# A change to a kernel

A Trainium2 kernel in Tile. Each change is traced through the code before it is run; then its result is given, and at the end why.

## The inputs

From the reference program:

~~~python
D_MODEL = 1024
BATCH = 1
SEQ = 256
DEPTH = 2
CTX_LEN = 256
GRID_W = 64
N_HEADS = 8
N_KV_HEADS = 2
KV_GROUP = N_HEADS // N_KV_HEADS
HEAD_DIM = 128
ATTN_WIDTH = N_HEADS * HEAD_DIM
KV_WIDTH = N_KV_HEADS * HEAD_DIM
ROPE_AXIS_DIM = HEAD_DIM // 2
ROPE_THETA = 10000.0
Q_BLOCK = 128
HYENA_WIDTH = D_MODEL // 2
HYENA_PROJ = 3 * HYENA_WIDTH
SHORT_CONV = 3
FILTER_EMB = 33
FILTER_BANDS = (FILTER_EMB - 1) // 2
FILTER_HIDDEN = 64
FILTER_OUT_GAIN = 0.05
DECAY_TARGET = 1e-2
FAST_DECAY_PCT = 0.3
SLOW_DECAY_PCT = 1.5
N_BRANCHES = 2
GATE_WIDTH = N_BRANCHES * D_MODEL
PROJ_WIDTH = ATTN_WIDTH + 2 * KV_WIDTH + HYENA_PROJ + GATE_WIDTH
PROJ_SPLITS = (ATTN_WIDTH, ATTN_WIDTH + KV_WIDTH, ATTN_WIDTH + 2 * KV_WIDTH,
               ATTN_WIDTH + 2 * KV_WIDTH + HYENA_PROJ)
D_FF = (8 * D_MODEL + 3 * 256 - 1) // (3 * 256) * 256
N_MOD = 6
EPS = 1e-6
DEPTH_2 = 1
MEM_LEN = 256
HEAD_DIM_2 = 64
CONV_CH = D_MODEL // 4
ATTN_HEADS = (3 * D_MODEL // 4) // HEAD_DIM_2
def setup_inputs(seed=0):
    out = dict(first_inputs(seed))
    for name, value in second_inputs(seed + 1).items():
        if name != "x":
            out[name + "_2"] = value
    return out
def setup_inputs(seed=0):
    import zlib
    import numpy as np
    out = dict(_drawn_inputs(seed))
    spreads = {}
    factors = {'q_norm': 8.0,
     'k_norm': 8.0,
     'conv_b': 3.909,
     'mix_norm_g_2': 2.735,
     'conv_dw_b_2': 3.619,
     'conv_ln_g_2': 4.065,
     'conv_ln_b_2': 5.256,
     'conv_out_g_2': 4.342,
     'attn_out_g_2': 4.543,
     'xattn_norm_g_2': 8.0,
     'mem_norm_g_2': 8.0,
     'moe_norm_g_2': 2.698,
     'b_group_2': 4.195,
     'b_router_2': 8.0,
     'final_norm_g_2': 2.848}
    for name, (base, spread) in spreads.items():
        noise = np.random.default_rng([zlib.crc32(name.encode()), seed]).standard_normal(out[name].shape)
        drawn = base * np.exp(spread * noise) if base else spread * noise
        out[name] = jnp.asarray(drawn.astype(out[name].dtype))
    for name, factor in factors.items():
        out[name] = (out[name] * factor).astype(out[name].dtype)
    return out
~~~

## The kernel

This version passes the check below. Parts that the changes do not touch are left out, as marked.

~~~python
import collections
import itertools
import numpy as np
import concourse.bass as bass
import concourse.tile as tile
from concourse import mybir
from concourse.bass import ds
F32 = mybir.dt.float32
F32R = mybir.dt.float32r
BF16 = mybir.dt.bfloat16
I32 = mybir.dt.int32
AF = mybir.ActivationFunctionType
OP = mybir.AluOpType
AX = mybir.AxisListType.X
D = 1024
KC = D // 128
# ... lines 17 to 22 left out
NE = 32
# ... lines 24 to 33 left out
def column_parameters(p):
# ... lines 35 to 42 left out
    for l in range(2):
        add(f"b_mod{l}", _cols(p["b_mod"][l]))
# ... lines 45 to 52 left out
    for i, b in enumerate(("filt_b1", "filt_b2", "filt_b3")):
# ... lines 54 to 62 left out
def shape_tables():
# ... lines 64 to 67 left out
    col = (pos % 64).astype(np.float32)
    ang = np.concatenate([row[:, None] * inv, col[:, None] * inv], axis=1).astype(np.float64)
# ... lines 70 to 88 left out
    t["ident"] = np.eye(128, dtype=np.float32)
# ... lines 90 to 105 left out
def host_arrays(p):
    p = {k: np.asarray(v) for k, v in p.items()}
    a = {}
    fm = lambda x: x.reshape(SEQ, D).T.reshape(KC, 128, SEQ)
    a["xT"] = np.ascontiguousarray(np.concatenate([fm(p["x"]), fm(p["ctx"])], axis=2).transpose(1, 0, 2))
    a["cols"], at = column_parameters(p)
    a["w_mod"] = np.stack([np.ascontiguousarray(
        w.reshape(KC, 128, 3, 2, 1024).transpose(2, 0, 3, 1, 4)) for w in p["w_mod"]])
    for n, src in (("w_in", "w_in"), ("w_oa", "w_o_attn"), ("w_oh", "w_o_hyena"), ("w_out", "w_out"),
                   ("w_gu", "w_gate_up"), ("w_dn", "w_down")):
        a[n] = np.stack([_units(w) for w in p[src]])
    a["filt_w1"] = np.concatenate(list(p["filt_w1"]), axis=1)
    a["filt_w23"] = np.zeros((128, 256), np.float32)
    for i, w in enumerate((p["filt_w2"], p["filt_w3"])):
# ... lines 120 to 128 left out
    for n, src in (("w_out2", "w_out_2"), ("w_xq", "w_xq_2"), ("w_xk", "w_xk_2"), ("w_xv", "w_xv_2"),
                   ("w_xo", "w_xo_2")):
        a[n] = _units(p[src][0])
    wr = np.concatenate([p["w_group_2"][0], p["w_router_2"][0]], axis=1)
    a["w_route"] = np.ascontiguousarray(wr.reshape(KC, 128, 36).transpose(1, 0, 2))
# ... lines 134 to 164 left out
class Timer:
# ... lines 166 to 169 left out
    FIX = {"PE": 0.0, "DVE": 0.06, "ACT": 0.1, "POOL": 0.9, "DMA": 0.0}
    PER = {"DVE": 1.04e-3, "ACT": 0.83e-3, "POOL": 2e-3}
    def __init__(self):
        self.free = dict.fromkeys(self.FIX, 0.0)
        self.wrote, self.read = {}, {}
    def issue(self, engine, op, aps, kw):
        outs = [aps[0]] + ([kw["accum_out"]] if kw.get("accum_out") is not None else [])
        ins = aps[1:] + [v for k, v in kw.items() if k != "accum_out" and isinstance(v, bass.AP)]
        size = max(int(np.prod(a.shape[1:])) for a in aps)
        if op == "dma_start":
            engine = "DMA"
            start, cost = max(self.free["DMA"], self.free["PE"]), int(np.prod(aps[0].shape)) * 4 / 360e3
        else:
            start = self.free[engine]
            if engine == "PE":
# ... lines 185 to 187 left out
                if "tile_position" in kw:
# ... lines 189 to 192 left out
        for a in ins:
            t, e = self.wrote.get(a.name, (0.0, engine))
            start = max(start, t + (self.LAG if e != engine else 0.0))
        for a in outs:
            t, e = self.wrote.get(a.name, (0.0, engine))
            if e != engine:
                start = max(start, t + self.LAG)
            t, e = self.read.get(a.name, (0.0, engine))
# ... lines 201 to 203 left out
        self.free[engine] = end
        late = self.LATE if engine == "DMA" else 0.0
        for a in ins:
            if self.read.get(a.name, (0.0, engine))[0] <= end:
# ... lines 208 to 210 left out
    def there(self, x):
# ... lines 212 to 219 left out
        return self.wrote.get(x.name, (0.0, ""))[0] + self.LAG
class Engine:
    def __init__(self, timer, engine, name):
        self.timer, self.engine, self.name = timer, engine, name
    def __getattr__(self, op):
        fn, timer, name = getattr(self.engine, op), self.timer, self.name
        def call(*args, **kw):
            aps = [a for a in args if isinstance(a, bass.AP)]
            if aps:
                timer.issue(name, op, aps, kw)
# ... lines 230 to 232 left out
class Engines:
    def __init__(self, nc, timer):
        self.tensor = Engine(timer, nc.tensor, "PE")
        self.vector = Engine(timer, nc.vector, "DVE")
        self.scalar = Engine(timer, nc.scalar, "ACT")
        self.gpsimd = Engine(timer, nc.gpsimd, "POOL")
        self.sync = Engine(timer, nc.sync, "DMA")
        self.values_load = nc.values_load
class Stream:
# ... lines 242 to 246 left out
    def load(self):
        net, (key, unit) = self.net, self.order[self.loaded]
        src = net.a[key[0]]
        for i in key[1:]:
            src = src[:, i] if isinstance(i, slice) else src[i]
        if len(src.shape) == 3:
            src = src.rearrange("p k c -> p (k c)")
        n = src.shape[1]
        t = net.u([128, n])
        net.nc.sync.dma_start(t, src)
        self.raw[self.loaded] = t
        self.loaded += 1
    def prepare(self):
# ... lines 260 to 262 left out
        hi, lo = (Part(net.u([128, n], F32R).rearrange("p (k c) -> p k c", c=128)) for _ in range(2))
# ... lines 264 to 266 left out
    def run(self):
        if self.order is None:
            return
        t, n = self.net.timer, len(self.order)
        while self.loaded < min(n, self.pos + self.loads):
            self.load()
        now = t.free["PE"]
        while self.split < min(self.loaded, self.pos + self.splits):
            d = self.split - self.pos
            if t.there(self.raw[self.split]) > max(now, t.free["ACT"]) + self.net.SOON or \
                    d and max(t.free["ACT"], t.free["DVE"]) > now + self.net.EASE:
                break
            self.prepare()
    def get(self, *key, unit=True):
        self.seen.append((key, unit))
        if self.order is None:
            self.pos += 1
            yield ()
            return (Part(Null(), 0), Part(Null(), 0)) if unit else Null()
        i = self.pos
        assert self.order[i] == (key, unit), (self.order[i], key)
        while self.loaded <= i:
            self.load()
        if not unit:
            t = self.raw[i]
            yield (t,)
            self.pos += 1
            self.split = self.pos
            return self.raw.pop(i)
        if i not in self.got:
            yield (self.raw[i],)
        while i not in self.got:
            self.prepare()
        self.pos += 1
        return self.got.pop(i)
class Squares:
    def __init__(self, net, T):
        self.net, self.T, self.acc, self.ps = net, T, None, None
        self.adds, self.sums = 6 * T // 512 - 1, 2 * T // 512 + 1
    def add(self, xs, last=False):
        net = self.net
        for x in xs:
            first = not last and self.acc is None
            t = net.wp.tile([128, 512], F32, name="acc", tag="acc", bufs=1) if first else net.tmp()
            net.nc.scalar.activation(t.rearrange("p (c t) -> p c t", t=self.T), x, AF.Square)
            if first:
                self.acc = t
            else:
                net.defer(lambda t=t: self.sum(t) if last else self.plus(t), t, engine="PE" if last else "DVE")
    def plus(self, t):
        self.net.nc.vector.tensor_add(self.acc, self.acc, t)
        self.adds -= 1
        if self.adds == 0:
            self.net.defer(lambda: self.sum(self.acc), self.acc, engine="PE")
    def sum(self, t):
        first = self.ps is None
        if first:
            self.ps = self.net.ps()[:, :self.T // 128]
        self.sums -= 1
        self.net.token_sums(self.ps, [t[:, c:c + self.T] for c in range(0, 512, self.T)], first, self.sums == 0)
    def all(self):
        net = self.net
        while self.sums and not net.dry:
            net.tick()
            if self.sums and (net.first_pending() < net.timer.free["PE"] + net.GAP or not net.fill()):
                net.force()
        net.flush()
        return self.ps
# ... lines 335 to 340 stand in the diff
    AFTER = 3
    BEFORE = 4
    MORE = 1
    HALVES = 2
    WARM = 24
    GAP = 0.6
    AHEAD = (6, 16, 27, 34, 27, 28)
    def __init__(self, tc, a, at, orders, dbg, stop):
        self.tc, self.a, self.at, self.dbg, self.stop = tc, a, at, dbg, stop
        self.dry = orders is None
        self.timer = Timer()
        self.nc = tc if self.dry else Engines(tc.nc, self.timer)
        self.pending = collections.deque()
        self.fillers, self.bg = [], []
        self.ahead, self.piece, self.todo = 0, collections.deque(), self.pieces()
        o = orders or [None] * 4
        self.W = Stream(self, o[0], 3, 2)
        self.W_mod = Stream(self, o[1], 4)
        self.W_dft = Stream(self, o[2], 1)
        self.W_mem = Stream(self, o[3], 0, 0)
        self.streams = [self.W, self.W_mod, self.W_dft, self.W_mem]
    def u(self, shape, dt=F32):
        return self.wp.tile(shape, dt, name="u", tag="u", bufs=NSLOT)
    def tmp(self, shape=(128, 512), dt=F32):
        return self.wp.tile(list(shape), dt, name="t", tag="t", bufs=NTMP)
    def small(self, n, dt=F32):
        return self.wp.tile([128, n], dt, name="s", tag="s", bufs=24)
    def ps(self, shape=(128, 512), dt=F32):
        return self.pp.tile(list(shape), dt, name="ps", tag="ps", bufs=8)
    def col(self, name, j=0, n=1):
        i = self.at[name] + j
        return self.cols[:, i:i + n]
    def ahead_of(self, n):
        self.W.loads, self.W.splits = n + self.MORE, n
    def defer(self, fn, *deps, engine="DVE"):
        self.pending.append((deps, engine, fn))
    def tick(self):
        t = self.timer
        again = True
        while again:
            again = False
            for _ in range(len(self.pending)):
                deps, engine, fn = self.pending.popleft()
                if all(t.there(d) <= max(t.free["PE"], t.free[engine]) + self.NEAR for d in deps):
# ... lines 385 to 390 left out
        while len(self.piece) < self.ahead and t.free["DMA"] < t.free["PE"] + 2:
            self.pump(len(self.piece) + 1)
    def when(self, entry):
        return max((self.timer.there(d) for d in entry[0]), default=0.0)
# ... lines 395 to 406 left out
    def stall(self, deps):
        return max((self.timer.there(d) for d in deps), default=0.0) - self.timer.free["PE"]
# ... lines 409 to 472 left out
    def divide(self, items, parts=(), then=None):
        for hi, _, src, *f in items:
            self.nc.scalar.activation(hi, src, AF.Copy, scale=f[0] if f else 1.0)
        def rest():
            for hi, lo, src, *f in items:
                if f:
                    self.nc.vector.scalar_tensor_tensor(lo, src, f[0], hi.bitcast(F32), op0=OP.mult, op1=OP.subtract)
                else:
                    self.nc.vector.tensor_sub(lo, src, hi.bitcast(F32))
# ... lines 482 to 485 left out
        t = self.timer
        if not self.dry:
            eta = max(t.there(items[-1][0]), t.free["DVE"]) + 1.1e-3 * sum(int(np.prod(i[0].shape[1:])) for i in items)
# ... lines 489 to 496 left out
    def gemm(self, keys, xs, T=512, n=None, cuts=None, together=False, stream=None):
# ... lines 498 to 501 left out
        outs = [[] for _ in cuts[1:]]
# ... lines 503 to 511 left out
        if together:
            ws = []
            for key in keys:
                ws.append((yield from stream.get(*key)))
            self.ahead_of(self.AFTER)
            for j in range(len(cuts) - 1):
                for k in range(cuts[j], cuts[j + 1]):
# ... lines 519 to 524 left out
                    for i, w in enumerate(ws):
                        one(i, j, k, w, k == cuts[j] and i % m == 0)
        else:
            for i, key in enumerate(keys):
                w = yield from stream.get(*key)
# ... lines 530 to 548 left out
    def tmps(self, T):
        return [self.tmp().rearrange("p (c t) -> p c t", t=T) for _ in range(2 * T // 512)]
# ... lines 551 to 555 left out
    def chunks(self, n, T, pieces=1):
        parts, tiles = [], []
        for _ in range(n // 2):
            if T > SEQ:
                t = [self.u([128, 2, T], F32R) for _ in range(2)]
# ... lines 561 to 567 left out
    def divide_pair(self, parts, tiles, src):
        self.divide([(hi, lo, s) for (hi, lo), s in zip(tiles, src)], parts)
    def transpose(self, out, in_):
        self.nc.tensor.transpose(out, in_, self.ident)
    def token_sums(self, ps, accs, first=True, last=True):
        for n, acc in enumerate(accs):
            for i in range(acc.shape[1] // 128):
                self.nc.tensor.matmul(ps[:, i:i + 1], acc[:, i * 128:(i + 1) * 128], self.ones[:, 0:1],
# ... lines 576 to 579 left out
        self.nc.vector.tensor_scalar(v, ps, mul, add, op0=OP.mult, op1=OP.add)
# ... lines 581 to 588 left out
        ps = self.ps()[:, :accs[0].shape[1] // 128]
        self.token_sums(ps, accs)
        return (yield from self.spread_rms(ps, width, eps))
    def spread_rms(self, ps, width, eps=1e-6):
# ... lines 593 to 598 left out
    def modulated(self, xs, rb, gain, shift, out, streams=(0, 1), early=False):
        nc = self.nc
        T = SEQ * len(streams)
        def product(x):
            ts = self.tmps(T)
            for t, a in zip(ts, self.by_tile(x, T)):
# ... lines 605 to 609 left out
        parts, tiles = self.chunks(KC, T)
        out += parts
        for p, x in enumerate(xs):
            ts = done[p] if early else product(x)
            for c in range(2):
                t = ts[c * len(ts) // 2][:, c % (512 // T), :]
                for i, s in enumerate(streams):
                    o = t[:, i * SEQ:(i + 1) * SEQ]
                    j = 2 * p + c
                    if s or len(streams) == 1 and c:
                        nc.scalar.activation(o, o, AF.Identity, bias=shift(j, s), scale=gain(j, s))
# ... lines 621 to 624 left out
    def norm_gain(self, xs, rb, name, out):
# ... lines 626 to 628 left out
        for p, x in enumerate(xs):
            t = self.tmps(SEQ)[0]
            for c in range(2):
                nc.vector.scalar_tensor_tensor(t[:, c], x[:, c], self.col(name, 2 * p + c), rb, op0=OP.mult,
# ... lines 633 to 635 left out
    def modulation(self, l, grp):
        nc = self.nc
        ps = None
        for k in range(KC):
            if (l, grp) == (0, 0):
                self.W_dft.loads = min(k // 2, 1)
                self.W.loads = 0 if k < 4 else 3
                self.W_mod.loads = 8 if k < 4 else 2 * (KC - k)
            for half in range(2):
                w = yield from self.W_mod.get("w_mod", l, grp, k, half, unit=False)
                if ps is None:
                    ps = self.ps()
                for i in (2 * half, 2 * half + 1):
                    c = i % 2 * 512
                    nc.tensor.matmul(ps[32 * i:32 * i + 32, :], self.cs[:, k, :], w[:, c:c + 512],
                                     start=k == 0, stop=k == KC - 1, tile_position=(0, 32 * i))
                del w
                yield
        t = self.tmp()
        nc.scalar.activation(t, ps, AF.Copy)
        yield (t,)
        pt = self.ps()
        for b in range(4):
            self.transpose(pt[:, b * 128:(b + 1) * 128], t[:, b * 128:(b + 1) * 128])
        src = pt.rearrange("p (b i s) -> p i b s", b=4, i=4)[:, :, :, :2]
        m = self.mod[l][:, grp * 16:(grp + 1) * 16, :].rearrange("p (i b) s -> p i b s", b=4)
        bias = self.col(f"b_mod{l}", grp * 16, 16).rearrange("p (i b) -> p i b", b=4)
# ... lines 663 to 671 stand in the diff
    def sin_of(self, ps, i):
        nc = self.nc
        a, n, r = (self.tmp([128, 256]) for _ in range(3))
        nc.vector.tensor_scalar(a, ps, self.col(f"fb{i}"), self.col(f"ff{i}"), op0=OP.add, op1=OP.mult)
        self.reduce_angle(r, a, n)
        out = self.tmp([128, 256])
        nc.scalar.activation(out, r, AF.Sin)
        return out
    def reduce_angle(self, r, a, n):
        nc = self.nc
        magic = 12582912.0
        nc.vector.tensor_scalar(n, a, float(np.float32(1 / (2 * np.pi))), magic, op0=OP.mult, op1=OP.add)
        nc.vector.tensor_scalar(n, n, -magic, None, op0=OP.add)
        rest, cur = 2 * np.pi, a
        for bits in (9, 11, 11, 24):
            e = np.floor(np.log2(abs(rest)))
            q = 2.0 ** (e - bits + 1)
            c = np.round(rest / q) * q
            rest -= c
# ... lines 691 to 694 left out
    def dft_tables(self, which, use, shape, **axes):
        raw = yield from self.W_dft.get("dft", which, unit=False)
# ... lines 697 to 701 left out
    def load_filter(self):
        z, w1 = self.tmp()[:33, :256], self.tmp()[:33, :128]
        w23 = self.tmp()[:, :256]
# ... lines 705 to 707 left out
    def spectra(self, z, w1, w23):
# ... lines 709 to 713 left out
        for i, w in enumerate((w1, w23[:, :128], w23[:, 128:])):
# ... lines 715 to 719 left out
        for l in range(2):
# ... lines 721 to 723 left out
            for t in range(2):
# ... lines 725 to 728 left out
                f, b = self.tmp(), self.tmp()
# ... lines 730 to 735 left out
            del pf, pb
            for ri, src in ((0, hp), (1, hm)):
                self.K[l].append(self.u([128, 2, 512]))
                s = [Part(self.u([128, 2, 512], F32R)) for _ in range(2)]
                for t in range(2):
                    self.divide([(s[t][:, 0], s[t][:, 1], src[:, t])], [s[t]])
                for fb in range(2):
# ... lines 743 to 749 left out
                    nc.scalar.activation(self.K[l][ri][:, fb], ps, AF.Copy, scale=1.0 / 256)
            self.have_filter[l] = True
    def rope(self, ts):
# ... lines 753 to 755 left out
        sh = [self.tmp()[:, :n * SEQ].rearrange("p (c t) -> p c t", c=n) for _ in ts]
        cos, sin = (self.rope_t[:, i:i + 1, :].to_broadcast([128, n, SEQ]) for i in range(2))
        for t, r in zip(ts, sh):
# ... lines 759 to 763 left out
        for t, r in zip(ts, sh):
            nc.vector.tensor_add(t, t, r)
    def kv_proj(self, l, streams, kT, V):
# ... lines 767 to 774 left out
        def unit(c):
            w = yield from self.W.get("w_in", l, 8 + c)
            o = None
            for i, xs in enumerate(streams):
                for k0 in range(0, KC, 4):
                    while len(xs) < KC:
# ... lines 781 to 784 left out
                    for k in range(k0, k0 + 4):
                        for p in (*w, xs[k]):
                            self.need(p)
                        self.mm3(o[:, i * T:(i + 1) * T], w[0][:, k, :], w[1][:, k, :], xs[k][:, 0, :T],
                                 xs[k][:, 1, :T], k == 0, k == KC - 1)
            self.background()
            return o
        def turned(c, t):
            pt = self.ps()
            for i in range(4):
                self.transpose(pt[:, i * 128:(i + 1) * 128], t[:, i * 128:(i + 1) * 128])
            cs = slice(c * 128, (c + 1) * 128)
            self.divide([(vs[i][:, 0, cs], vs[i][:, 1, cs], pt[:, i * 128:(i + 1) * 128]) for i in range(4)], vs)
        def scaled(j):
            cs = self.ps()
            self.token_sums(cs, [sq[j]])
            r = self.rsqrt(cs[:, :4], 4, 1.0 / 128, 1e-6)
# ... lines 802 to 808 left out
        for j in range(2):
            o = yield from unit(j)
            sq.append(self.tmp())
            kg.append(self.tmp().rearrange("p (c t) -> p c t", c=1))
            nc.scalar.activation(sq[j], o, AF.Square)
            nc.scalar.activation(kg[j][:, 0], o, AF.Copy, scale=self.col(f"k_norm{l}"))
            self.defer(lambda j=j: scaled(j), sq[j], engine="PE")
        for c in range(2):
            o = yield from unit(2 + c)
            t = self.tmp()
            nc.scalar.activation(t, o, AF.Copy)
# ... lines 820 to 822 left out
    def q_proj(self, l, h, g, T, Q, R):
# ... lines 824 to 827 left out
        for p in range(2):
# ... lines 829 to 831 left out
            for a, b in zip(sq, pq):
                nc.scalar.activation(a, b, AF.Square)
            for a, b in zip(t, pq):
                nc.scalar.activation(a, b, AF.Copy, scale=self.col(f"q_norm{l}"))
            def sums(sq=sq, hd=hd):
                cs = self.ps()
                for c in range(2):
                    self.token_sums(cs[:, c * n:], [sq[c * len(sq) // 2][:, c % (512 // T)]])
                r = self.rsqrt(cs[:, :2 * n], 2 * n, 1.0, 128 * 1e-6)
# ... lines 841 to 847 left out
    def softmax(self, ps, n, scale):
        nc = self.nc
        m, nb, sm, rs = ([self.small(1) for _ in ps] for _ in range(4))
        P = [Part(self.tmp()) for _ in ps]
        for i, p in enumerate(ps):
            nc.vector.tensor_reduce(m[i], p[:, :n], axis=AX, op=OP.max)
        for i, p in enumerate(ps):
            nc.vector.scalar_tensor_tensor(nb[i], m[i], -1.0, scale[i], op0=OP.mult, op1=OP.mult)
        for i, p in enumerate(ps):
            nc.scalar.activation(P[i][:, :n], p[:, :n], AF.Exp, bias=nb[i], scale=scale[i], accum_out=sm[i])
# ... lines 858 to 861 left out
        for i in range(len(ps)):
            if not self.dry:
                P[i].eta = self.timer.there(sm[i]) + 0.8
            self.defer(lambda i=i: rest(i), sm[i])
        return P
    def times(self, out, x, col):
        t = self.timer.free
        if t["ACT"] < t["DVE"]:
            self.nc.scalar.activation(out, x, AF.Copy, scale=col)
        else:
            self.nc.vector.tensor_scalar(out, x, col, None, op0=OP.mult)
    def attention(self, kT, V, Q, R, units):
        nc = self.nc
        def scores(u, hs):
# ... lines 876 to 879 left out
            ps = [self.ps() for _ in hs]
            for hh, p in zip(hs, ps):
# ... lines 882 to 914 left out
        for u in units + [None]:
# ... lines 916 to 918 left out
            if last:
                v, PP = last
                yield PP
                PT = [turn(PP, kt) for kt in range(2)]
            if u:
                P += yield from score_steps(u, (2, 3))
            if last:
# ... lines 926 to 929 left out
                if v[3] > 2:
                    PT = [turn(PP, kt) for kt in range(2, 4)]
# ... lines 932 to 938 left out
    def short_conv(self, l, ps, c0, out, then=None):
# ... lines 940 to 943 left out
        for p, o, c in each:
            nc.scalar.activation(o, p, AF.Identity, bias=self.col(f"conv_b{l}", c), scale=self.col(f"conv_w1{l}", c))
        def rest():
            for p, o, c in each:
                o = o.rearrange("p (s t) -> p s t", t=SEQ)
                i = p.rearrange("p (s t) -> p s t", t=SEQ)
                nc.vector.scalar_tensor_tensor(o[:, :, 1:], i[:, :, :-1], self.col(f"conv_w0{l}", c), o[:, :, 1:],
                                               op0=OP.mult, op1=OP.add)
                nc.vector.scalar_tensor_tensor(o[:, :, :-1], i[:, :, 1:], self.col(f"conv_w2{l}", c), o[:, :, :-1],
# ... lines 953 to 956 left out
    def hy_vx(self, l, h, T, VX):
        pairs = self.pairs(T)
        for p in range(2):
# ... lines 960 to 962 left out
            def then(vx=vx, t=t, part=part):
# ... lines 964 to 966 left out
                for a, b in zip(self.by_tile(vx, T), t):
# ... lines 968 to 980 left out
            del pv
# ... lines 982 to 990 left out
    def hyena(self, l, T, VX, X0, HY):
# ... lines 992 to 996 left out
        for s in range(T // SEQ):
# ... lines 998 to 1008 left out
            for fb in range(2):
# ... lines 1010 to 1022 left out
                a, b, c, d = (self.tmp() for _ in range(4))
# ... lines 1024 to 1029 left out
                for ri, src in ((0, a), (1, c)):
                    self.divide([(Y[fb, ri][:, 0], Y[fb, ri][:, 1], src)], [Y[fb, ri]])
            ts = slice(s * SEQ, (s + 1) * SEQ)
            Gh, Gl = yield from self.dft_tables(1, 2 + 2 * l + s, "p (b t) -> p b t", b=4)
            for p in range(2):
                ps = None
                for c in range(2):
                    cs = slice((2 * p + c) * 128, (2 * p + c + 1) * 128)
# ... lines 1038 to 1041 left out
                    for fb in range(2):
                        for ri in range(2):
                            y, b = Y[fb, ri], ri * 2 + fb
                            self.need(y)
                            self.mm3(ps[:, c * SEQ:(c + 1) * SEQ], y[:, 0, cs], y[:, 1, cs], Gh[:, b], Gl[:, b],
# ... lines 1047 to 1090 left out
    def residual(self, ps, p, T, gate, then=None):
# ... lines 1092 to 1106 left out
    def ffn(self, l, h, T, then):
# ... lines 1108 to 1148 left out
    def layer(self, l, sums, then, start=()):
        nc = self.nc
        T = 512 if l == 0 else 256
        mod = self.mod[l]
# ... lines 1153 to 1176 left out
        for _ in norm:
# ... lines 1178 to 1184 left out
        self.W_mod.loads = 2
# ... lines 1186 to 1237 left out
        for _ in self.modulated([x[:, :, :T] for x in self.xp], rb, lambda j, s: g2[:, j, s:s + 1],
                                lambda j, s: mod[:, 24 + j, s:s + 1], h, (0, 1)[:T // SEQ]):
# ... lines 1240 to 1337 left out
    def turn_pair(self, ps, out, scale=None):
        t = self.tmps(SEQ)[0]
        self.nc.scalar.activation(t, ps, AF.Copy)
        def one():
            pt = self.ps().rearrange("p (k c) -> p k c", k=2)
# ... lines 1343 to 1352 left out
    def memory_norm(self):
# ... lines 1354 to 1359 left out
        acc = self.tmps(SEQ)[0]
# ... lines 1361 to 1385 left out
        nc.vector.tensor_reduce(m, ps, axis=AX, op=OP.max)
# ... lines 1387 to 1403 left out
    def turn_probs(self, P, o=None):
        self.need(P)
        pt = self.ps().rearrange("p (k q) -> p k q", k=2)
# ... lines 1407 to 1451 left out
    def dilated_attention(self, Q, K, V, A, then):
        nc = self.nc
        P, PT, turned = {}, {}, self.pairs(SEQ)
        for hd in range(HEADS2 + 3):
# ... lines 1456 to 1472 left out
            if hd >= 3:
# ... lines 1474 to 1477 left out
                pt = PT.pop(g)
                v = V[g // 4]
                ps = self.ps()[:, :SEQ]
                cs = slice(64 * (g % 4), 64 * (g % 4) + 64)
# ... lines 1482 to 1487 left out
    def conformer(self, C, out):
# ... lines 1489 to 1503 left out
        pt = self.ps().rearrange("p (i c) -> p i c", i=2)
# ... lines 1505 to 1510 left out
        nc.vector.tensor_reduce(mu, pt, axis=AX, op=OP.add)
# ... lines 1512 to 1536 left out
    def memory_attention(self, Q, O):
        P, PT = {}, {}
        for hd in range(MEM_HEADS + 2):
# ... lines 1540 to 1553 left out
            if hd >= 2:
# ... lines 1555 to 1558 left out
                pt = PT.pop(g)
                v = self.V2[g]
                ps = self.ps().rearrange("p (c q) -> p c q", c=2)
                for c in range(2):
                    cs = slice(128 * c, 128 * c + 128)
# ... lines 1564 to 1569 left out
    def second(self):
# ... lines 1571 to 1625 left out
        def queries():
            if not self.dry:
                self.ahead = self.AHEAD[0]
            for p0, n in ((0, 2), (2, 1), (3, 1)):
# ... lines 1630 to 1632 left out
                pq = yield from self.gemm(keys, hx, T, n=KC, together=n > 1)
# ... lines 1634 to 1660 left out
    def pump(self, n):
        if self.dry:
            return
        for name, e, k in itertools.islice(self.todo, max(0, n - len(self.piece))):
            src = self.a[name][e][k]
            if name != "w2":
                src = src.rearrange("p k c -> p (k c)")
            halves = self.spare.pop(0) if self.spare else None
            if halves is None:
                t = self.u([128, 1024])
                self.nc.sync.dma_start(t, src)
                halves = t[:, :512], t[:, 512:]
            else:
                for i, t in enumerate(halves):
                    self.nc.sync.dma_start(t, src[:, 512 * i:512 * i + 512])
            self.piece.append(halves)
    def start_moe(self):
# ... lines 1678 to 1680 left out
        self.wr = self.tmp()[:, :KC * 36].rearrange("p (k n) -> p k n", k=KC)
# ... lines 1682 to 1685 left out
        bef = self.tmp()
        nc.gpsimd.dma_start(bef[:, :128], a["before"])
        self.tri = self.tmp((128, 512), BF16)[:, :256].rearrange("p (a b) -> p a b", a=2)
        nc.vector.tensor_copy(self.tri[:, 0], bef[:, :128])
        nc.vector.memset(self.tri[:, 1], 1.0)
        nc.vector.tensor_mul(self.wr, self.wr, self.col("moe_norm_g", 0, KC)[:, :, None].to_broadcast([128, KC, 36]))
        self.se = Squares(self, SEQ)
        self.stash = [self.dp.tile([128, 2, SEQ], F32, name=f"stash{p}") for p in range(4)]
        self.acc = None
    def leave(self, p):
        nc = self.nc
        x = self.xs[p]
        self.se.add([x], last=p == 3)
        nc.gpsimd.dma_start(self.stash[p], x)
        def rest():
            if p == 0:
                self.acc = [[self.ps() for _ in range(2)] for _ in range(2)]
# ... lines 1703 to 1707 left out
            for i in range(2):
                for c in range(2):
                    c0 = (2 * (p % 2) + c) * 128
                    nc.tensor.matmul(self.acc[i][p // 2][:, c0:c0 + 128], x[:, c, i * 128:(i + 1) * 128], self.ident,
# ... lines 1712 to 1718 left out
    def route(self):
# ... lines 1720 to 1723 left out
        H = [[self.u([128, 2, 512], F32R) for _ in range(2)] for _ in range(2)]
        for b in range(2):
            for i in range(2):
                nc.scalar.activation(H[i][b][:, 0], self.acc[i][b], AF.Copy, scale=r[:, i:i + 1])
        def low(b, c=slice(None)):
            for i in range(2):
                V.scalar_tensor_tensor(H[i][b][:, 1, c], self.acc[i][b][:, c], r[:, i:i + 1],
                                       H[i][b][:, 0, c].bitcast(F32), op0=OP.mult, op1=OP.subtract)
        pp = self.ps()
        for _ in range(self.WARM):
            nc.tensor.matmul(pp[:, :128], self.ident, self.ident, start=True, stop=True)
# ... lines 1735 to 1751 left out
        m1, sel1, w = best(em, NE, self.ties[:, 4:])
# ... lines 1753 to 1755 left out
        M = self.tmp((128, 512), BF16)[:, :64].rearrange("p (i e) -> p i e", i=2)
# ... lines 1757 to 1766 left out
        OH = [self.u([128, NE, CAP], F32R) for _ in range(2)]
# ... lines 1768 to 1780 left out
        TT(t, m2, m1, op=OP.subtract)
# ... lines 1782 to 1801 left out
    def moe(self):
        nc = self.nc
        self.spare = [tuple(self.tab[:, i:i + 2].rearrange("p a b -> p (a b)") for i in (0, 2))]
        self.spare += [(self.tmp(), self.tmp()) for _ in range(self.HALVES)]
# ... lines 1806 to 1810 left out
        acc = self.acc
# ... lines 1812 to 1815 left out
        def gather(b):
            for k in range(0, KC, 2):
                if b < 2:
                    t = self.tmp().rearrange("p (c s) -> p c s", c=2)
# ... lines 1820 to 1834 left out
                nc.vector.tensor_scalar(X[b, k], ps[:, 0], self.col("moe_norm_g", k), None, op0=OP.mult)
                nc.scalar.activation(X[b, k + 1], ps[:, 1], AF.Copy, scale=self.col("moe_norm_g", k + 1))
                yield
        def rest():
# ... lines 1839 to 1847 left out
            B.extend(self.u([128, 4, SEQ], F32R) for _ in range(2))
# ... lines 1849 to 1867 left out
        for g in range(8):
            pg, pu = self.ps(), self.ps()
            for kq in range(4):
# ... lines 1871 to 1873 left out
                for po in (pg, pu):
                    ws = [self.piece.popleft() for _ in range(4)]
                    for kk in range(2):
                        k = 2 * kq + kk
                        for i in range(4):
                            e = 4 * g + i
                            nc.tensor.matmul(po[32 * i:32 * i + 32], X[g // 2, k][:, e % 8 * CAP:(e % 8 + 1) * CAP],
                                             ws[i][kk], start=k == 0, stop=k == KC - 1,
                                             tile_position=(0, 32 * i))
                    del ws
                    self.pump(self.AHEAD[3 if g == 0 else 4 if g == 1 else 5])
            t = self.tmp()
            nc.scalar.activation(t, pg, AF.Silu)
            nc.vector.tensor_mul(t, t, pu)
            del pg, pu, po
            pt = self.ps()
            for f in range(4):
                self.transpose(pt[:, f * 128:(f + 1) * 128], t[:, f * 128:(f + 1) * 128])
            at = self.tmp().rearrange("p (f s) -> p f s", f=4)
            nc.vector.tensor_copy(at, pt.rearrange("p (f s) -> p f s", f=4))
            if g == 7:
                self.overflow(acc, self.r, self.over, self.count)
            py = [self.ps(), self.ps()]
            for f in range(4):
                ws = [self.piece.popleft() for _ in range(4)]
                for b in range(2):
                    for i in range(4):
                        nc.tensor.matmul(py[b][32 * i:32 * i + 32], at[:, f, 32 * i:32 * i + 32],
                                         ws[i][b], start=f == 0, stop=f == 3,
                                         tile_position=(0, 32 * i))
                del ws
                self.pump(self.AHEAD[4 if g <= 1 else 5])
                for _ in itertools.islice(more, 3):
                    pass
            for b in range(2):
                y = self.u([128, 2, 512], F32R)
                nc.scalar.activation(y[:, 0], py[b], AF.Copy, scale=gs[:, g:g + 1])
                nc.vector.scalar_tensor_tensor(y[:, 1], py[b], gs[:, g:g + 1], y[:, 0].bitcast(F32), op0=OP.mult,
                                               op1=OP.subtract)
                for part, i in ((0, 0), (0, 1), (1, 0), (1, 1)) if b == 0 else ((0, 0), (1, 0), (0, 1), (1, 1)):
                    nc.tensor.matmul(acc[i][b], B[g // 4][:, g % 4, i * 128:(i + 1) * 128], y[:, part],
                                     start=False, stop=False, skip_group_check=True)
        sm = self.small(4)
        o = [self.u([128, 2, 512]) for _ in range(2)]
        for b in range(2):
            for i in range(2):
                t = self.tmp()
                nc.scalar.activation(t, acc[i][b], AF.Square, accum_out=sm[:, 2 * i + b:2 * i + b + 1])
                nc.vector.tensor_mul(o[i][:, b], acc[i][b], gain[0][:, b * 512:(b + 1) * 512])
# ... lines 1923 to 1925 left out
        for i in range(2):
            for b in range(2):
                if b:
                    nc.scalar.activation(o[i][:, b], o[i][:, b], AF.Copy, scale=r[:, i:i + 1])
# ... lines 1930 to 1932 left out
    def overflow(self, acc, r, over, count):
        tc, nc = self.tc, self.nc
        n = nc.values_load(count[0:1, 0:1], min_val=0, max_val=SEQ)
        with tc.If(n > CAP):
            rb = self.ps()[:, :SEQ]
            self.spread(rb, r)
            hfs = [self.u([128, 4, SEQ]) for _ in range(2)]
            hf = [hfs[k // 4][:, k % 4] for k in range(KC)]
            for p in range(4):
                nc.sync.dma_start(hfs[p // 2][:, p % 2 * 2:p % 2 * 2 + 2], self.stash[p])
            for k in range(KC):
                nc.vector.scalar_tensor_tensor(hf[k], hf[k], self.col("moe_norm_g", k), rb,
                                               op0=OP.mult, op1=OP.mult)
            with tc.For_i(0, NE) as e:
                w = {}
                for name in ("w1", "w3", "w2"):
                    w[name] = [self.u([128, 1024]) for _ in range(4)]
                    for q in range(4):
                        src = self.a[name][ds(e, 1), q]
                        if name == "w2":
                            src = src.rearrange("o p c -> p (o c)")
                        else:
                            src = src.rearrange("o p k c -> p (o k c)")
                        nc.sync.dma_start(w[name][q], src)
                col = self.small(2)
                nc.vector.tensor_copy(col.rearrange("p (i o) -> p i o", o=1), over[:, :, ds(e, 1)])
                gate = self.ps()[:, :SEQ]
                self.spread(gate, col)
                gt = self.tmp()[:, :SEQ]
                nc.vector.tensor_copy(gt, gate)
                for f in range(4):
                    ps = [self.ps()[:, :SEQ] for _ in range(2)]
                    for p, name in zip(ps, ("w1", "w3")):
                        for k in range(KC):
                            c0 = k % 2 * 512 + f * 128
                            nc.tensor.matmul(p, w[name][k // 2][:, c0:c0 + 128], hf[k], start=k == 0,
                                             stop=k == KC - 1)
                    t = self.tmp()[:, :SEQ]
# ... lines 1971 to 1973 left out
                    for i in range(2):
                        for b in range(2):
                            nc.tensor.matmul(acc[i][b], t[:, i * 128:(i + 1) * 128],
                                             w["w2"][f][:, b * 512:(b + 1) * 512], start=False, stop=False,
                                             skip_group_check=True)
    def dump_x(self, name):
        for j in range(KC):
            self.dump(f"{name}_{j}", self.xp[j // 2][:, j % 2, :SEQ])
    def dump(self, name, t):
        if self.dbg and name in self.dbg:
            self.flush()
            self.nc.sync.dma_start(self.dbg[name], t)
    def program(self):
        tc, a = self.tc, self.a
        with tc.tile_pool(name="const", bufs=1) as self.cp, tc.tile_pool(name="work", bufs=1) as self.wp, \
                tc.tile_pool(name="psum", bufs=1, space=bass.MemoryType.PSUM) as self.pp, \
                tc.tile_pool(name="dram", bufs=1, space=bass.MemoryType.DRAM) as self.dp, tc.manual_schedule():
            cp, nc = self.cp, self.nc
            filt = self.load_filter()
            self.cols = cp.tile([128, a["cols"].shape[1]], F32, name="cols")
            nc.sync.dma_start(self.cols, a["cols"])
            self.ident = cp.tile([128, 128], F32, name="ident")
            nc.sync.dma_start(self.ident, a["ident"])
            self.load_x()
# ... lines 1998 to 2003 stand in the diff
            nc.vector.memset(self.cs, 0.0)
            nc.scalar.activation(self.cs[:, :, 0], self.col("c", 0, 8), AF.Silu)
            nc.scalar.activation(self.cs[:, :, 1], self.col("c_ctx", 0, 8), AF.Silu)
            self.mod = [cp.tile([128, 48, 2], F32, name=f"mod{l}") for l in range(2)]
            self.K, self.have_filter = [[], []], [False, False]
# ... lines 2009 to 2015 stand in the diff
            self.layer(0, sums[0], self.squares(sums[1], 512), entry(spectra))
            for j in range(KC):
                self.dump(f"L0x{j}", self.xp[j // 2][:, j % 2])
            self.layer(1, sums[1], self.enter)
            for j in range(KC):
                self.dump(f"L1x{j}", self.xp[j // 2][:, j % 2, :SEQ])
            if self.stop == 1:
                return
            self.second()
            if self.stop == 2:
                return
            self.moe()
def trace(tc, aps, at, dbg=None, stop=None):
    order = Net(Null(), {k: Null() for k in aps}, at, None, None, None)
    order.program()
    Net(tc, aps, at, [s.seen for s in order.streams], dbg, stop).program()
def kernel(**inputs):
    import concourse.bacc as bacc
    from concourse.bass_utils import run_bass_kernel_spmd
# ... lines 2035 to 2043 left out
~~~

## The check

Each version is built for the chip and then run in the instruction-level simulator with its race detector on. The run must end, and the outputs must be finite and agree with the reference within bounds. A version can fail by a data race, a semaphore race, a deadlock, NaN or inf, wrong values, a read of memory that it has not written, or a refusal by the build. The simulator fills memory that was never written with NaN and refuses most reads of bytes that still belong to an earlier tile. Tile gives a tile its slot at its first write; tiles of one tag take their slots in the order in which the code first writes them, while other ready work may be reordered; a deadlock over slots is found when the kernel is built.

## Change 1, to the kernel above

~~~diff
--- before.py
+++ after.py
@@ -335,6 +335,7 @@
 class Net:
     TOL = 0.15
     EASE = 1.5
+    BEHIND = 0.5
     PACE = 1.5
     NEAR = 0.1
     SOON = 0.1
@@ -663,9 +664,43 @@
         for s in range(2):
             nc.vector.tensor_add(m[:, :, :, s], src[:, :, :, s], bias)
         yield
+    def modulation_sums(self, l, grp):
+        nc, eng = self.nc, self.nc.vector
+        vectors = (0, 1) if (l, grp) in ((0, 1), (0, 2), (1, 0)) else (0,)
+        for half in range(2):
+            acc = [self.u([128, 1024]) for _ in vectors]
+            for k in range(KC):
+                w = yield from self.W_mod.get("w_mod", l, grp, k, half, unit=False)
+                for s, a in zip(vectors, acc):
+                    c = self.cs[:, k, s:s + 1]
+                    if k == 0:
+                        eng.tensor_scalar(a, w, c, None, op0=OP.mult)
+                    else:
+                        eng.scalar_tensor_tensor(a, w, c, a, op0=OP.mult, op1=OP.add)
+                del w
+                yield (self.timer.free["DVE"] - self.BEHIND,)
+            yield acc
+            ps = self.ps()
+            for i, (s, b) in enumerate((s, b) for s in vectors for b in range(2)):
+                nc.tensor.matmul(ps[32 * i:32 * i + 32, :], self.ones32, acc[s][:, b * 512:(b + 1) * 512],
+                                 start=True, stop=True, tile_position=(0, 32 * i))
+            del acc
+            n = 64 * len(vectors)
+            t = self.tmp()
+            nc.scalar.activation(t[:n], ps[:n], AF.Copy)
+            yield (t,)
+            pt = self.ps()
+            for b in range(4):
+                nc.tensor.transpose(pt[:, b * n:(b + 1) * n], t[:n, b * 128:(b + 1) * 128], self.ident[:n, :n])
+            src = pt[:, :4 * n].rearrange("p (b v i s) -> p v i b s", b=4, v=len(vectors), i=2)
+            m = self.mod[l][:, grp * 16 + half * 8:grp * 16 + half * 8 + 8, :].rearrange("p (i b) s -> p i b s", b=4)
+            bias = self.col(f"b_mod{l}", grp * 16 + half * 8, 8).rearrange("p (i b) -> p i b", b=4)
+            for s in vectors:
+                nc.vector.tensor_add(m[:, :, :, s], src[:, s, :, :, 0], bias)
+            yield
     def gain_columns(self, l, which, m):
         g = self.cp.tile([128, KC, 2], F32, name=f"g{which}{l}")
-        for s in range(2):
+        for s in range(1 if (l, which) == (1, "ffn") else 2):
             self.nc.vector.scalar_tensor_tensor(g[:, :, s], self.mod[l][:, m * 8:m * 8 + 8, s], 1.0,
                                                 self.col(f"norm_{which}{l}", 0, 8), op0=OP.add, op1=OP.mult)
         return g
@@ -1998,6 +2033,8 @@
             self.rope_t = cp.tile([128, 2, SEQ], F32, name="rope_t")
             self.ones = cp.tile([128, 1], F32, name="ones")
             nc.vector.memset(self.ones, 1.0)
+            self.ones32 = cp.tile([128, 32], F32, name="ones32")
+            nc.vector.memset(self.ones32, 1.0)
             self.mhalf = cp.tile([128, 8], F32, name="mhalf")
             nc.vector.memset(self.mhalf, -0.5)
             self.cs = cp.tile([128, KC, 32], F32, name="cs")
@@ -2009,7 +2046,7 @@
             spectra = self.spectra(*filt)
             sums = [Squares(self, 512) for _ in range(2)]
             entry = lambda *gens: [[g, ()] for g in gens]
-            m0, m1 = ([self.modulation(l, g) for g in range(l == 0, 3)] for l in range(2))
+            m0, m1 = ([self.modulation_sums(l, g) for g in range(l == 0, 3)] for l in range(2))
             self.start_second()
             self.before = {(0, 1): entry(*m0), (0, 2): entry(m1[0], self.rotary_tables(), self.memory_norm()),
                            (1, 1): entry(*m1[1:]), (1, 2): []}
~~~

### Trace

**Step 1: the hunks in order.**
- `BEHIND = 0.5` is a constant of `Net`, used with the Python-side timer.
- `modulation_sums` takes up to two `u` slots as `acc`, short-lived `ps`/`pt` banks, one `t` tile and the `W_mod` stream. It writes `self.mod[l]`.
- `gain_columns` computes only s=0 for layer 1 "ffn".
- `ones32` is a const tile [128,32], 128 bytes per partition, memset to 1.
- `m0, m1` now come from `modulation_sums`: groups 1,2 of layer 0 and 0,1,2 of layer 1. Group (0,0) is not in this list.

**Step 2: the weight layout under the swapped loops.** The key is `("w_mod", l, grp, k, half)`. The host array is `reshape(KC,128,3,2,1024).transpose(2,0,3,1,4)`, so after `l` the indices are grp, k, half, giving [128,1024]. Element [p,n] is weight row 128k+p and column 2048·grp+1024·half+n. The old loop had k outside and half inside; the new one reverses that. Does `assert self.order[i] == (key, unit)` trip? The order is recorded by a dry run through this same generator, so it carries the new order. The chooser between background entries is left out. It already had two generators of this stream in one entry list.

**Step 3: the accumulation.** At k=0 `tensor_scalar(a, w, c, None, op0=OP.mult)` writes all 1024 columns of a new `acc`. At k=1, 4 and 7, `scalar_tensor_tensor(a, w, c, a, ...)` computes w·c+a. `c = self.cs[:, k, s:s+1]` is a [P,1] fp32 scalar, legal on VectorE. Columns 0 and 1 of `cs` are written by the two Silu activations in `program`. Could the in-place read be stale? The Trainium skill's page "VectorE: DVE Perf Modes" warns that DRAIN does not make a same-engine read-after-write safe. Tile tracks RAW on `acc` and emits the wait. Output and input cover identical elements, and all SBUF operands start at partition 0, so the quadrant hang does not arise.

**Step 4: reduction over partitions.** `ones32` as lhsT is [128,32] and rhs is [128,512] fp32, so the output is [32,512], one 2 KiB bank wide. With two vectors i runs 0..3 as (s,b)=(0,0),(0,1),(1,0),(1,1), at partitions 0, 32, 64, 96. With one vector i is 0,1. `acc[s]` has an entry for each s. Do four `start=True` matmuls in one bank erase each other? The PSUM page puts the zero region at bank × quadrants written, and each writes its own quadrant once. They share one row tile, with K=128, and differ only in column tile, which that page allows at the same time. Every row equals the full sum over p and k.

**Step 5: copy and transposes.** `n` is 128 or 64. `t[:n]` receives `ps[:n]`, exactly the written rows. Each transpose takes [n,128] with `self.ident[:n, :n]` and gives [128,n] at `b*n`; the last ends at column 512 or 256, inside one bank. These are fp32 into fp32. No later matmul accumulates there, so the bits do not matter.

**Step 6: unpacking.** The row index in t is 32·(2v+i)+s. Column b·n+32·(2v+i)+s matches `"p (b v i s)"`, with the s extent inferred as 32 in both cases. `src[:, s, :, :, 0]` is [128,2,4]. The target is column grp·16+half·8+4i+b. The source weight column is 1024·half+512·i+128·b+p, which is chunk 8·half+4i+b. Sample: half 1, i=1, b=3 gives chunk 15, the last of the group. The bias is sliced at the same base with the same split. One input is PSUM and one SBUF, within the limit of one PSUM tensor input.

**Step 7: what is no longer written.** Groups (1,1) and (1,2) write only s=0, leaving `mod[1][:,16:48,1]` as NaN. Who reads it? The ffn gain reads chunks 32 to 39 and is cut to s=0 for `(1, "ffn")`. The ffn shift `mod[:, 24 + j, s]` and `g2[:, j, s:s+1]` run over `(0, 1)[:T // SEQ]`; with T=256 in layer 1 that is s=0. The mixing norm's shift and scale are chunks 0 to 15, group 0, and (1,0) writes both vectors. Gate reads sit in left-out lines, as do the `gain_columns` calls, but layer 1 works at T=256. Layer 0 groups 1 and 2 write both. Old `modulation` still serves (0,0), since `range(l == 0, 3)` starts at 1 for layer 0.

**Step 8: slots.** The new generator holds up to two `u` slots over eight weight steps, beside the loaded weights. `NSLOT` and the layers' peak are not printed, so this total cannot be formed. `del acc` comes after the last matmul is emitted. PSUM: the old form held one bank from k=0 to the end; the new one takes a bank only after k=7. Do the undeleted `ps` and `pt` pin banks through half 1? In `moe`, at g=1, four `acc`, `pt`, two `py`, and new `pg, pu` make nine names over 8 slots in passing code. A surviving Python name therefore does not pin a slot; the last access frees it. PSUM pressure falls during accumulation. Remaining risk: two additional `u` slots.

**Step 9: the yields.** `yield acc` gives a list of APs. `yield (self.timer.free["DVE"] - self.BEHIND,)` gives a float that reaches `timer.there(d)`. The printed end of `there` uses `x.name`; its earlier branches are left out, so acceptance of a number is not visible. In the dry run `self.timer` exists, so the expression itself evaluates.

**Step 10: order of first use.** `ones32` is memset before `self.before` is built, and its first reader is in a generator run by `layer`. Tile tracks that dependency too. Heavier VectorE load changes the timer's choices.

**Step 11: weighing.** Arithmetic, layout, banks and operands all close. The riskiest new access is layer 1's read of modulation columns whose s=1 half is unwritten; `(0, 1)[:T // SEQ]` and the cut `range` in `gain_columns` close it. Left open are the room for two more `u` slots, which would appear as a deadlock at build, and the float in `there`, which would stop the build. Neither is shown to fail, so the forecast is a pass, with deadlock as the leading alternative.

Verdict before the run: it passes the check (chance of passing: 73 in 100).

### Result

The version passed the check.

## Why change 1 passed

A near version read memory that it had not written, or went out of bounds:

~~~text
RuntimeError: Attempt to read data for sbuf tensor mod1_98 (id: 21) accessed memory that's uninitialized
~~~

From that version to this one:

~~~diff
--- before.py
+++ after.py
@@ -701,5 +701,5 @@
     def gain_columns(self, l, which, m):
         g = self.cp.tile([128, KC, 2], F32, name=f"g{which}{l}")
-        for s in range(2):
+        for s in range(1 if (l, which) == (1, "ffn") else 2):
             self.nc.vector.scalar_tensor_tensor(g[:, :, s], self.mod[l][:, m * 8:m * 8 + 8, s], 1.0,
                                                 self.col(f"norm_{which}{l}", 0, 8), op0=OP.add, op1=OP.mult)
~~~

The change stops writing part of `self.mod[1]`. For groups (1,1) and (1,2), `vectors` is `(0,)`, so chunks 16 to 47 get only column s=0. Previously `for s in range(2)` in `modulation` filled both columns.

The easiest place to break is the gain computed over whole chunks. `gain_columns` would read `self.mod[l][:, m * 8:m * 8 + 8, s]` for s=1 as well, even though layer 1 never uses that gain. The line `for s in range(1 if (l, which) == (1, "ffn") else 2)` stops that read.

The near version has only `range(2)` there, and its message names tensor `mod1_98` as uninitialized. The message gives no instruction, but the one differing line makes the s=1 ffn read of layer 1 the cause.

The other printed ffn reads in layer 1 use `(0, 1)[:T // SEQ]`, which is `(0,)` at T=256. Group (1,0) and layer 0 groups 1 and 2 write both vectors. The deciding rule comes from the message and the check: memory must be written before it is read.

The four column-tile matmuls each start their own quadrant of one bank. The PSUM page limits the zero region to the bank and the quadrants written, so none clears another's bits.

The trace in hindsight. The forecast was right. Step 7 decided it: it found `mod[1][:,16:48,1]` unwritten and named both guards, the cut range and `(0, 1)[:T // SEQ]`. Recounted: chunk 8+4+3=15, at most 4·128=512 columns, partitions 0, 32, 64, 96, and nine PSUM names at g=1 in `moe`.

In step 7 the gain's chunks 32 to 39, the mixing norm's 0 to 15 and the gate reads rest on left-out calls. Step 8's claim that a Python name pins no slot is an inference. The pass settles that the two extra `u` slots cause no build deadlock and that the float yielded in step 9 is accepted by the build. Behaviour on a chip was not run.

To carry over. When a change stops computing one column of a shared parameter tile, check every reader of that column, including precomputed gains whose result is never used.
